# A change to a kernel

A Trainium2 kernel in raw Bass. Each change is traced through the code before it is run; then its result is given, and at the end why.

## The inputs

From the reference program:

~~~python
D_MODEL = 1024
BATCH = 1
SEQ = 2048
DEPTH = 1
DEC_BATCH = 8
DEC_SEQ = 8
PAST_LEN = 4096
PAGE_SIZE = 128
N_MIXERS = 4
W_GRP = D_MODEL // N_MIXERS
D_IN = 9 * W_GRP
LRU_HEADS = 4
LRU_HD = W_GRP // LRU_HEADS
LRU_CONV = 4
LRU_C = 8.0
SCONV_W = 3
S5_CH = 16
S5_GROUPS = W_GRP // S5_CH
S5_STATE = 64
ATT_HEADS = 4
HEAD_DIM = W_GRP // ATT_HEADS
PATTERNS = ((128, 1), (512, 4), (2048, 16))
MAX_WINDOW = 2048
Q_BLK = 128
REL_BUCKETS = 32
REL_MAX_DIST = 2048
N_GROUPS = 4
EXP_PER_GROUP = 8
N_EXPERTS = N_GROUPS * EXP_PER_GROUP
TOP_K = 2
D_EXPERT = 512
MOE_BLK = 128
EPS = 1e-6
NEG = -1e30
kernel_name = 'hybrid_parallel_groups_decode_step'
~~~

The reference program's inputs, by name, type and shape:

~~~text
x_prompt: float32 [1, 2048, 1024]
x_sample: float32 [8, 8, 1024]
c_prompt: float32 [1, 1024]
c_sample: float32 [8, 1024]
state_lru_h: float32 [1, 8, 256]
state_lru_conv: float32 [1, 8, 3, 256]
state_sconv: float32 [1, 8, 2, 256]
state_s5_re: float32 [1, 8, 16, 64]
state_s5_im: float32 [1, 8, 16, 64]
cache_win_k: float32 [1, 8, 2048, 4, 64]
cache_win_v: float32 [1, 8, 2048, 4, 64]
rel_bias: float32 [32, 4]
mod_w: float32 [1, 1024, 6144]
mod_b: float32 [1, 6144]
norm_mix: float32 [1, 1024]
norm_ffn: float32 [1, 1024]
w_in: float32 [1, 1024, 2304]
lru_conv_w: float32 [1, 4, 256]
lru_conv_b: float32 [1, 256]
lru_wa: float32 [1, 4, 64, 64]
lru_ba: float32 [1, 256]
lru_wx: float32 [1, 4, 64, 64]
lru_bx: float32 [1, 256]
lru_lambda: float32 [1, 256]
sconv_w: float32 [1, 3, 256]
s5_log_dt: float32 [1, 16]
s5_a_re: float32 [1, 16, 64]
s5_a_im: float32 [1, 16, 64]
s5_b_re: float32 [1, 16, 64, 16]
s5_b_im: float32 [1, 16, 64, 16]
s5_c_re: float32 [1, 16, 16, 64]
s5_c_im: float32 [1, 16, 16, 64]
s5_d: float32 [1, 256]
s5_glu_w: float32 [1, 256, 512]
s5_glu_b: float32 [1, 512]
q_norm: float32 [1, 64]
k_norm: float32 [1, 64]
out_norm: float32 [1, 1024]
w_out: float32 [1, 1024, 1024]
router_g_w: float32 [1, 1024, 4]
router_g_b: float32 [1, 4]
router_e_w: float32 [1, 1024, 32]
router_e_b: float32 [1, 32]
moe_w_gate: float32 [1, 32, 1024, 512]
moe_w_up: float32 [1, 32, 1024, 512]
moe_w_down: float32 [1, 32, 512, 1024]
~~~

## The kernel

This version passes the check below. Parts that the changes do not touch are left out, as marked.

~~~python
from contextlib import ExitStack
import numpy as np
import concourse.bass as bass
from concourse import mybir
F32 = mybir.dt.float32
I32 = mybir.dt.int32
ALU = mybir.AluOpType
ACT = mybir.ActivationFunctionType
AX = mybir.AxisListType
P = 128
D = 1024
KT = D // P
TP = 2048
NB, NS = 8, 8
T = TP + NB * NS
W = 256
NT = -(-T // P)
# ... lines 18 to 23 left out
GH = 8
# ... lines 25 to 34 left out
BK = 32
QB = 128
L1 = 384
# ... lines 38 to 68 left out
    for step in schedule:
# ... lines 70 to 72 left out
def build(nc, A, O):
    with ExitStack() as ctx:
        sems = {}
        def S(name):
            name = AGAIN.get(name, name)
            if name not in sems:
                sems[name] = ctx.enter_context(nc.semaphore(name))
            return sems[name]
        def linker(eng, name):
            count = [0]
            def link(ins):
                count[0] += 1
                ins.then_inc(S(name), 1)
                eng.wait_ge(S(name), count[0])
            return link
        arena = ctx.enter_context(nc.sbuf_tensor("arena", [P, 53200], F32))
        top = [0]
        def take(n, at=None):
            if at is None:
                at = top[0]
                top[0] += n
            assert at + n <= 53200, (at, n)
            return arena[:, at:at + n]
        bank = [ctx.enter_context(nc.psum_tensor(f"bank{i}", [P, 512], F32)) for i in range(8)]
# ... lines 97 to 107 left out
        lg = take(NT * 36).rearrange("p (i n) -> p i n", i=NT)
        zero = lg.rearrange("p i n -> p (i n)")[:, 0:512]
        s5_at = top[0]
# ... lines 111 to 140 left out
        tst = take(512).rearrange("p (n c) -> p n c", n=4)
        kss = take(24).rearrange("p (n h) -> p n h", n=3)
        t1 = take(1024, s5_at).rearrange("p (h k) -> p h k", h=4)
        t2 = take(2048, s5_at + 1024).rearrange("p (h k) -> p h k", h=4)
        tabc = take(3088, s5_at)
        tabs = tabc
        rbx = take(4, s5_at + 3088)
        top[0] = s5_at + 3072
        grow = take(3072).rearrange("p (n d) -> p n d", n=3)
        ts = take(2056, s5_at + 3072)
        mw = take(48).rearrange("p (n h) -> p n h", n=12)
        hsel = take(4)
        so = take(64)
        sst = take(4)
        assert top[0] <= h_at
        top[0] = h_at
        ssb = take(2048).rearrange("p (n k) -> p n k", n=4)
        pt = take(2048).rearrange("p (n k) -> p n k", n=4)
        ost = take(2 * 264).rearrange("p (n h c) -> p n h c", n=2, h=4)
# ... lines 160 to 163 left out
        qb = take(512, kc_at + 6408).rearrange("p (b n m) -> p b n m", b=NB, n=2)
# ... lines 165 to 178 left out
        osq = take(256)
        nrow = take(1024)
        assert top[0] <= m_at
# ... lines 182 to 187 stand in the diff
        halves = [(h, slice(64 * h, 64 * h + 64), slice(512 * h, 512 * h + 512)) for h in range(2)]
        mixl = take(2 * 768).rearrange("p (n k t) -> p n k t", n=2, k=6)
        ma = take(2 * 528).rearrange("p (n q h c) -> p n q h c", n=2, q=2, h=4)
# ... lines 191 to 205 left out
        pay = take(NT * 8).bitcast(I32).rearrange("p (i k w) -> p i k w", i=NT, k=2)
        payf = take(NT * 8, top[0] - NT * 8).rearrange("p (i k w) -> p i k w", i=NT, k=2)
        slot = take(24).rearrange("p (n i k) -> p n i k", n=3, k=2)
        rowi = take(NT * 2).bitcast(I32).rearrange("p (i k) -> p i k", k=2)
# ... lines 210 to 222 left out
        top[0] = s5_at
# ... lines 224 to 251 left out
        def dram(name, shape, dt=F32):
            return nc.dram_tensor(name, shape, dt).ap()
        mod_d = dram("mod_d", (9, 6144))
        z_d = dram("z_d", (12, P, T))
# ... lines 256 to 261 stand in the diff
        sk3_d = dram("sk3_d", (4, NS, L3))
        att_d = dram("att_d", (2, TP, 264))
        smp_d = dram("smp_d", (NB, 4, NS, 64))
        h2_d = dram("h2_d", (T, D))
        tok_d = dram("tok_d", (P * NBLK, 4), I32)
# ... lines 267 to 269 left out
        def tile(i):
            return ([("qkv", i)] if i < NT else []) + ([("qkn", i - 1)] if 1 <= i <= NT else []) + ([("qkt", i - 2)] if i >= 2 else [])
        SCHEDULE = [("mod",), ("norm1",), *(("z", i, c) for c in range(3) for i in range(2)), ("modp", 0),
# ... lines 273 to 275 left out
                    *zc(6, 1, 2, 3, 4), *zc(7, 0), ("s5prep", 1), *zc(7, 1, 2, 3), ("s5a", 1, 0), *zc(7, 4), *zc(8, 0), ("s5a", 1, 1),
                    *zc(8, 1), ("s5a", 1, 2), *zc(8, 2), ("s5a", 1, 3), *zc(8, 3, 4), ("s5b", 1), *zc(9, 0, 1, 2), ("s5c", 1),
                    *zc(9, 3, 4), *zc(10, 0, 1, 2), ("gluy",), *zc(10, 3, 4), ("tabl",), ("glu", 0), *zc(11, 0, 1), ("wq",), *zc(11, 2, 3, 4), ("glu", 1),
# ... lines 279 to 294 stand in the diff
            return [(f, n) for f, n in [("ao", u - 3), *pair, ("at", u - 1), ("ap", u - 2)] if 0 <= n < NU]
        VPART = ((0, 4), (4, 8), (8, 11))
        def sample(u):
            out = [("qb",)] if u == 4 else []
            if u in (28, 56):
                out.append(("so", u // 28 - 1))
            hf, n = divmod(u, 28)
            if hf < 2:
                for f, first in (("sS", 5), ("sV", 18)):
                    for p in range(2):
                        if 0 <= n - first - 6 * p < 3:
                            out.append((f, 2 * hf + p, n - first - 6 * p))
                if n == 13:
                    out += [("sB", hf), ("sE", hf)]
                if 15 <= n < 18:
                    out.append(("sT", hf, n - 15))
            return out
        def tiles(i, j):
            out = [[("pe", i - 1, 1), ("x", i - 1), ("m1", i + 1)],
                   [("m2", i + 1), ("l", i - 2), ("mx", i + 1), ("xt", i)],
# ... lines 315 to 321 left out
            if (i, j) in ((-1, 4), (9, 0)):
                out.append(("grow", int(i > 0)))
            out = [s for s in out if s[0] == "grow" or 0 <= s[1] < NT - (s[0] == "l2")]
            if (i, j) in ((-1, 4), (10, 2)):
                out.append(("growv", int(i > 0)))
            if (i, j) in ((NT, 2), (NT, 3)):
                out = [("l2", NT - 2)] + out if j == 2 else [s for s in out if s[0] != "l2"]
            if (i, j) == (7, 0):
                out.append(("rinit",))
            if (i, j) == (9, 5):
                out.append(("pre",))
# ... lines 333 to 340 left out
        ROUTE.setdefault((NT + 1, 2), []).extend([("w1",)] + [(f, 4) for f in RSTEPS] + [("ut",)])
        FIRST_ROW = 48
        for u in range(FIRST_ROW + 8 * (NT + 4)):
# ... lines 344 to 347 left out
        def batch(b):
            return range(4 * b, min(4 * b + 4, NT))
        ZN = {s[1:]: n for n, s in enumerate(s for s in SCHEDULE if s[0] == "z")}
        TILES = {"A": 10, "s5prep": 4, "s5a": 4, "s5b": 5, "s5c": 8, "outA": 5, "outB": 5, "outC": 5, "glu": 10, "qkt": 1, "tab": 7}
        base = ring_plan(SCHEDULE, TILES)
        RB = 4
        def mx(n):
            return bank[3 + n % RB][:, :]
# ... lines 356 to 358 left out
        DONE = ("s5prep", "s5b", "gluo", "outCn", "As", "outAn", "B", "outBn")
# ... lines 360 to 372 left out
        def barrier(eng):
# ... lines 374 to 380 left out
                        eng.drain().then_inc(S("cleared"), 1)
                    eng.wait_ge(S("cleared"), 1)
                    eng.sem_inc(S("second_part"), 1)
# ... lines 384 to 389 stand in the diff
            for name, before, n in signals:
                eng.wait_ge(S(name), before)
                eng.sem_inc(S(name), n)
# ... lines 393 to 399 left out
        block = ctx.enter_context(nc.Block())
        @block.sync
        def _(sp):
# ... lines 403 to 467 left out
                    sp.dma_start(O["y"][T + P:T + P + 64].rearrange("p (h d) -> p h d", h=2), zero[0:64].unsqueeze(1).broadcast_to([64, 2, 512])).then_inc(S("st_zero"), 16)
            def qkt(step, i):
                r, t0 = rows(i), i * P
# ... lines 471 to 482 stand in the diff
                barrier(sp)(step, n)
            def tabl(step):
                sp.wait_ge(S("s5_y"), 2)
# ... lines 486 to 488 left out
            def tab(step, n):
# ... lines 490 to 492 left out
                if n == 1:
                    sp.wait_ge(S("st_tab"), 16)
                    for h in range(4):
                        row = tab_d[h:h + 1]
                        sp.dma_start(sk1_d[h], row[:, 0:L1].broadcast_to([P, L1])).then_inc(S("st_skew"), 16)
                        sp.dma_start(sk2_d[h], row[:, L1:L1 + L2].broadcast_to([P, L2])).then_inc(S("st_skew"), 16)
                        sp.dma_start(sk3_d[h], row[:, L1 + L2:].broadcast_to([8, L3])).then_inc(S("st_skew"), 16)
# ... lines 500 to 526 stand in the diff
            def row_att(step, i):
                t0 = i * P
                if i >= 2:
                    sp.wait_ge(S("mrg_o"), i - 1)
                if i < NT - 1:
                    for q in range(2):
                        sp.wait_ge(S(f"st_att{q}"), 64 * (i // 4 + 1))
                    sp.dma_start(ma[:, i % 2].rearrange("p q h c -> p q (h c)"),
                                 att_d[:, t0:t0 + P].rearrange("q t c -> t q c")).then_inc(S(f"ld_ma{i % 2}"), 16)
# ... lines 536 to 555 left out
            def grows(step, own):
                if own:
                    sp.wait_ge(S("att_s"), NU)
# ... lines 559 to 573 left out
            def pre(step):
                sp.wait_ge(S("att_s"), NU)
                sp.wait_ge(S("att_pv"), NU)
                weights_of(0, None)
            def stored(step):
# ... lines 579 to 583 left out
                sp.wait_ge(S("b7_free"), B7["l", NT - 1] + 1)
                weights_of(1, None)
                for h, rr, c in halves:
                    sp.dma_start(fin[rr, 0], O["y"][TP:T, c]).then_inc(S("ld_fin"), 16)
                    g2 = mod_d[1:9, 5 * D + 512 * h:5 * D + 512 * h + 512]
                    sp.dma_start(fin[rr, 1], g2.unsqueeze(1).broadcast_to([NB, NS, 512])).then_inc(S("ld_fin"), 16)
            def moe(step):
# ... lines 591 to 597 left out
                for h, rr, c in halves:
                    sp.dma_start(fin[rr, 2], O["y"][T + P:T + P + 64, c]).then_inc(S("ld_sums"), 16)
                sp.wait_ge(S("y_fin"), 1)
                for h, rr, c in halves:
                    sp.dma_start(O["y"][TP:T, c], fin[rr, 2]).then_inc(S("st_fin"), 16)
# ... lines 603 to 607 left out
        def _(pool):
# ... lines 609 to 620 left out
            def load_xa(j):
                xa = ztile(XA, j)
                pool.dma_start(buf[5][:, 3:3 + TP], xa[:, 0:TP]).then_inc(S("ld_lru"), 16)
                pool.dma_start(buf[5][:, 3 + TP:3 + TP + 88].rearrange("p (b s) -> p b s", b=NB)[:, :, 3:11],
                               xa[:, TP:T].rearrange("p (b s) -> p b s", b=NB)).then_inc(S("ld_lru"), 16)
# ... lines 626 to 704 left out
            def bar(step, n):
# ... lines 706 to 709 left out
            def smp(step):
                def keys(b):
                    if b >= 2:
                        pool.wait_ge(S("smp_s"), b - 1)
                    pool.dma_start(kc[:, b % 2], A["kc"][b]).then_inc(S(f"ld_kc{b % 2}"), 16)
                def values(b):
# ... lines 716 to 718 left out
                    pool.dma_start(vn[0:8, b % 2], O["v"][TP + 8 * b:TP + 8 * b + 8]).then_inc(S(f"ld_vc{b % 2}"), 16)
# ... lines 720 to 744 left out
                pool.wait_ge(S("smp_exp"), 2)
# ... lines 746 to 776 left out
            def moe(step):
                def gather(n, s):
# ... lines 779 to 782 left out
                    pool.tensor_copy(tokc[:, s:s + 1].unsqueeze(1), toks[:, bass.ds(b, 1), 0:1]).then_inc(S("tok_copied"), 1)
                    pool.wait_ge(S("tok_copied"), n + 1)
                    pool.sem_inc(S("xg_turn"), 1)
                    pool.indirect_dma_start(out=xg[:, s], out_offset=None, in_=h2_d,
                                            in_offset=bass.IndirectOffsetOnAxis(ap=tokc[:, s:s + 1], axis=0)).then_inc(S(f"ld_xg{s}"), 16)
                def factors(n, s):
                    b = entry(pool, blk, n, 0, NBLK - 1)
                    pool.tensor_copy(cur[:, s:s + 1], toks[:, bass.ds(b, 1), 2:4]).then_inc(S("cur_copied"), 1)
                def add(n, s):
# ... lines 792 to 795 left out
                    pool.tensor_copy(sidx[:, s:s + 1].unsqueeze(1), toks[:, bass.ds(b, 1), 1:2]).then_inc(S("sid_copied"), 1)
# ... lines 797 to 813 left out
                pool.wait_ge(S("st_tok"), 16 * 2 * NT)
# ... lines 815 to 832 left out
        def _(act):
# ... lines 834 to 913 left out
            def lru(step, j):
# ... lines 915 to 917 left out
                for q, (dst, b) in enumerate(((buf[3], "ba"), (buf[0], "bx"))):
                    for c, (t0, w) in enumerate(CHUNKS):
                        n = base[step] + 5 * q + c
                        act.wait_ge(S("mx_full"), n + 1)
                        link(act.activation(dst[:, t0:t0 + w], mx(n)[:, 0:w], ACT.Sigmoid, bias=V(b, j)))
# ... lines 923 to 933 left out
            def s5_out(step, j):
                for g in range(GH):
                    n = base[step] + g
                    act.wait_ge(S("mx_full"), n + 1)
                    link(act.copy(buf[7 + j][:, g * NC:(g + 1) * NC], mx(n)[:, 0:NC]))
# ... lines 939 to 945 left out
            def glu(step, h):
                for m in (2 * h, 2 * h + 1):
                    for c, (t0, w) in enumerate(CHUNKS):
                        n = base[step] + 5 * (m % 2) + c
                        act.wait_ge(S("mx_full"), n + 1)
                        link(act.activation(buf[m][:, t0:t0 + w], mx(n)[:, 0:w],
# ... lines 952 to 961 left out
            def out(step):
                act.wait_ge(S("mixer_done"), done_before(step[0]))
                for c, (t0, w) in enumerate(CHUNKS):
                    n = base[step] + c
                    act.wait_ge(S("mx_full"), n + 1)
                    link(act.activation(buf[2][:, t0:t0 + w], mx(n)[:, 0:w], ACT.Ln, bias=eps_c, scale=1.0 / W))
# ... lines 968 to 970 left out
            def qkv(step, i):
# ... lines 972 to 975 left out
                link(act.copy(vst[0:r, i % 2], bank[7][HIGH if i == NT - 1 else slice(0, P), 0:256]))
# ... lines 977 to 982 left out
            def qkn(step, i):
                r = rows(i)
                act.wait_ge(S("qk_ss"), i + 1)
# ... lines 986 to 998 stand in the diff
                if n == 1:
                    for q in range(2):
                        act.wait_ge(S(f"st_v{q}"), 16 * (9 - q))
                barrier(act)(step, n)
                act.preload_act_table_set("natural_log_exp_and_others")
            def tab(step):
                for c in range(7):
                    w = min(512, L1 + L2 + L3 - 512 * c)
                    n = base[step] + c
                    act.wait_ge(S("mx_full"), n + 1)
                    link(act.copy(tabs[64:68, 512 * c:512 * c + w], mx(n)[0:4, 0:w]))
                    act.sem_inc(S(f"mx_free{n % RB}"), 1)
                act.sem_inc(S("tab_done"), 1)
            def att_exp(step, u):
                w = 128 * len(BLOCKS[u // 4][4])
                act.wait_ge(S("att_max"), u + 1)
                link(act.activation(ssb[:, u % 4, 0:w], ssb[:, u % 4, 0:w], ACT.Exp, bias=ost[:, (u // 4) % 2, u % 4, 64:65], scale=-1.0,
                                    accum_out=ost[:, (u // 4) % 2, u % 4, 65:66]))
                act.sem_inc(S("att_exp"), 1)
            def att_turned(step, u):
                if u % 2:
                    w = 128 * len(BLOCKS[u // 4][4])
# ... lines 1021 to 1023 left out
                    link(act.copy(pt[:, u % 4, 0:w], bank[2 + u % 2][:, 0:w]))
                    act.sem_inc(S("att_ptA"), 1)
            def smp_exp(step, hf):
                act.wait_ge(S("smp_max"), hf + 1)
                link(act.activation(spp, sss, ACT.Exp, bias=sst[:, 1:2], accum_out=sst[:, 2:3]))
                act.sem_inc(S("smp_exp"), 1)
            def smp_turned(step, hf, q):
                act.wait_ge(S("smp_pT"), 3 * hf + q + 1)
                w = 4 if q < 2 else 2
                link(act.copy(spt[:, 4 * q:4 * q + w], bank[5 + q][:, 0:P * w].rearrange("p (n m) -> p n m", m=P)))
                if q == 2:
                    link(act.copy(spt[0:8, 10], bank[7][0:8, 2 * P:3 * P]))
                act.sem_inc(S("smp_pt"), 1)
            def mrg_exp(step, i):
                if i < NT - 1:
# ... lines 1039 to 1056 left out
            def own_half(step, i, q):
                if i == NT - 1 and q == 0:
                    act.wait_ge(S("prj_mm"), 2 * i + 2)
                    act.wait_ge(S(f"st_x1{i % 2}"), 16 * (i // 2))
                    link(act.copy(x1[LOW, i % 2, 512:1024], bank[6][HIGH]))
# ... lines 1062 to 1089 left out
            def logits_out(step, i):
                act.wait_ge(S("b7_full"), B7[step] + 1)
                link(act.copy(lg[:, i], bank[7][:, 0:36]))
# ... lines 1093 to 1099 left out
            def ranks(step, b):
# ... lines 1101 to 1104 left out
                for q in range(2):
                    link(act.copy(rk[:, q, 0:n], bank[7][:, P * q:P * q + 32 * n].rearrange("p (i e) -> p i e", i=n)))
                act.sem_inc(S("b7_free"), 1)
                act.sem_inc(S("rt_mm"), 1)
            def moe(step):
                act.wait_ge(S("route_done"), 1)
                def xt_half(n, s):
                    act.wait_ge(S("xT_mm"), n * 2 + 2)
                    act.copy(xgT[:, s, 4:8], bank[1][:, :].rearrange("p (k t) -> p k t", k=4)).then_inc(S("xtA"), 1)
# ... lines 1114 to 1124 left out
                def out(n, s):
# ... lines 1126 to 1129 left out
                    with act.If(entry(act, two, n) > 0):
                        ready()
                        act.copy(yb[:, s, 512:1024], bank[5][:, :]).then_inc(S("yA"), 1)
                    with act.Else():
                        ready()
                        act.copy(yb[LOW, s, 512:1024], bank[5][HIGH, :]).then_inc(S("yA"), 1)
# ... lines 1136 to 1151 left out
                silu(0)
                xt_half(1, 1)
                act.wait_ge(S("ld_g2"), 16)
# ... lines 1155 to 1161 stand in the diff
        def _(dve):
            link = linker(dve, "dve_own")
            TT, STT, TS = dve.tensor_tensor, dve.scalar_tensor_tensor, dve.tensor_scalar
            def bc(ap, w):
                return ap.unsqueeze(2).broadcast_to([ap.shape[0], ap.shape[1], w])
            def s5par(step):
                ar, ai, ldt, stp, ex, ang, mag, co, si, abr, abi, zr, zi, m8, t1, t2 = (s5p[:, n] for n in range(16))
# ... lines 1169 to 1174 left out
                def reduce_angle(dst, shift):
                    link(TS(dst, ang, shift, None, ALU.add))
                    link(TS(mag, dst, float(0.5 / np.pi), 12582912.0, ALU.mult, ALU.add))
                    link(TS(mag, mag, 12582912.0, None, ALU.subtract))
                    link(STT(dst, mag, -6.28125, dst, ALU.mult, ALU.add))
                    link(STT(dst, mag, float(-(2 * np.pi - 6.28125)), dst, ALU.mult, ALU.add))
                    link(TS(dst, dst, 3.1415925, -3.1415925, ALU.min, ALU.max))
                reduce_angle(t1, 0.0)
# ... lines 1183 to 1205 left out
                link(TT(t1, ar, ar, ALU.mult))
                link(TT(t2, ai, ai, ALU.mult))
                link(TT(t1, t1, t2, ALU.add))
                link(dve.reciprocal(t1, t1))
# ... lines 1210 to 1212 left out
                link(TT(zr, zr, t1, ALU.mult))
# ... lines 1214 to 1216 left out
                link(TT(zi, zi, t1, ALU.mult))
# ... lines 1218 to 1248 left out
            def mod_rows(p):
                dve.wait_ge(S("rows_zero"), 1)
                dve.wait_ge(S("mod_mm"), p + 1)
                for h in range(2):
                    rr = slice(64 * h, 64 * h + 9)
# ... lines 1254 to 1264 left out
            def modp(step, p):
                dve.wait_ge(S(f"ld_modb{p}"), 64)
                dve.wait_ge(S("modp_mm"), p + 1)
                for h in range(4):
                    rr = slice(32 * h, 32 * h + 9)
# ... lines 1270 to 1361 left out
            def sconv(step, j):
                pp, ps = buf[6], buf[6][:, 2 + TP:2 + TP + 80].rearrange("p (b s) -> p b s", b=NB)
# ... lines 1364 to 1398 left out
            def s5prep(step, j):
                X, Y, CX, CY = (s5b[:, n, GH * j:GH * j + GH] for n in range(4))
                gs = slice(GH * j, GH * j + GH)
                t1 = buf[3][:, 0:128].rearrange("p (g c) -> p g c", g=GH)
# ... lines 1403 to 1448 left out
            def s5_turn(step, j):
# ... lines 1450 to 1456 left out
                for q in range(4):
                    n = b0 + q
                    dve.wait_ge(S("mx_full"), n + 1)
                    g2 = slice(2 * q, 2 * q + 2)
                    link(TT(tmp[:, g2], mx(n)[:, :].rearrange("p (g n) -> p g n", g=2), st[:, g2], ALU.mult))
# ... lines 1462 to 1470 left out
                link(TT(sj, mx(n)[:, 0:64].rearrange("p (g b) -> p g b", g=GH), bc(pwi[:, CL, gs], NB), ALU.mult))
# ... lines 1472 to 1490 left out
            def out(step):
                row = {"outAn": 0, "outBn": 2, "outCn": 4}[step[0]]
# ... lines 1493 to 1519 left out
            def att_max(step, u):
                ps = BLOCKS[u // 4][0]
                w = 128 * len(BLOCKS[u // 4][4])
# ... lines 1523 to 1528 stand in the diff
                    dve.wait_ge(S("att_pT"), u - 3)
                dve.wait_ge(S("att_s"), u + 1)
                m = ost[:, (u // 4) % 2, u % 4, 64:65]
                link(dve.tensor_tensor_reduce(out=ssb[:, u % 4, 0:w], in0=bank[u % 2][:, 0:w], in1=tab[:, tab.shape[1] - w:],
                                              scale=-1.0, scalar=3e38, op0=ALU.add, op1=ALU.min, accum_out=m))
                dve.sem_inc(S("att_max"), 1)
            def att_turned(step, u):
                if u % 2 == 0:
                    w = 128 * len(BLOCKS[u // 4][4])
# ... lines 1538 to 1542 left out
            def att_out(step, u):
                if u % 4 == 3:
                    bk = u // 4
                    dve.wait_ge(S("att_pv"), u + 1)
# ... lines 1547 to 1553 stand in the diff
                        rr = slice(64 * hx, 64 * hx + 64)
                        link(dve.tensor_copy(qb[rr, :, hp, 8 * (2 * hp + hx):8 * (2 * hp + hx) + 8],
                                             qkT[rr, hp, TP:T].rearrange("p (b s) -> p b s", b=NB)))
                dve.sem_inc(S("qb_ready"), 1)
            def smp_max(step, hf):
# ... lines 1559 to 1561 left out
                if hf:
                    dve.wait_ge(S("smp_exp"), 1)
# ... lines 1564 to 1588 left out
            def mrg_max(step, i):
                if i == NT - 1:
# ... lines 1591 to 1598 left out
            def mrg_sum(step, i):
# ... lines 1600 to 1603 left out
                if i < NT - 1:
# ... lines 1605 to 1629 left out
            def prj_gate(step, i, q):
# ... lines 1631 to 1638 left out
                else:
                    dve.wait_ge(S("prj_mm"), 2 * i + 1 + (q or i == NT - 1))
# ... lines 1641 to 1663 left out
            def route_group(step, b):
# ... lines 1665 to 1675 left out
                dve.wait_ge(S("b7_free"), B7["l" if batch(b)[-1] == NT - 1 else "l2", batch(b)[-1]] + 1)
# ... lines 1677 to 1765 left out
            def moe(step):
# ... lines 1767 to 1785 left out
                def out(n, s):
                    def scaled(rr):
# ... lines 1788 to 1791 left out
                        TT(yb[rr, s, 0:512], bank[4][rr, :], fac[rr, 0:512], ALU.mult).then_inc(S("yH"), 1)
                        dve.wait_ge(S("yA"), n + 1)
                        TT(yb[rr, s, 512:1024], yb[rr, s, 512:1024], fac[rr, 512:1024], ALU.mult).then_inc(S("yV"), 1)
# ... lines 1795 to 1817 left out
            run({"modp": modp, "s5par": s5par, "norm1": norm1, "Ac": conv, "Ap": lru, "As": scan, "B": sconv, "s5tab": s5tab,
                 "s5prep": s5prep, "s5a": s5_in, "s5b": s5_turn, "gluy": gluy, "gluo": gluo, "outAn": out, "outBn": out, "outCn": out,
                 "qkv": qkv, "qkn": qkn, "bar": barrier(dve),
# ... lines 1821 to 1824 left out
        def _(pe):
            mm = pe.matmul
# ... lines 1827 to 1849 left out
            def sums(c):
# ... lines 1851 to 1854 left out
                mm(bank[SUMB[c]][:, 0:w], ones, ssum[:, c % 2, 0:w], start=True, stop=True).then_inc(S("norm1_mm"), 1)
# ... lines 1856 to 1885 left out
            def lru(step, j):
                pe.wait_ge(S("lru_y"), j + 1)
                pe.wait_ge(S("ld_gatew"), 16)
                for q in range(2):
                    for c, (t0, w) in enumerate(CHUNKS):
                        n = base[step] + 5 * q + c
                        mx_take(pe, n)
                        mm(mx(n)[:, 0:w], gatew[:, 2 * q + j, :], buf[4 * (j + 1)][:, t0:t0 + w], start=True, stop=True).then_inc(S("mx_full"), 1)
# ... lines 1894 to 1912 left out
            def s5_in(step, j, h):
# ... lines 1914 to 1917 left out
                for m in range(2):
                    for q, e in enumerate((emat, emat2)):
                        n = base[step] + 2 * m + q
                        mx_take(pe, n)
                        mm(mx(n)[:, 0:NC], e[:, 2 * h + m, :], ub[:, 2 * h + m, :], start=True, stop=True).then_inc(S("mx_full"), 1)
            def s5_turn(step, j):
# ... lines 1924 to 1926 left out
                for q in range(4):
                    n = base[step] + q
                    mx_take(pe, n)
                    mm(mx(n), jmat, gg[:, 2 * q:2 * q + 2, :], start=True, stop=True).then_inc(S("mx_full"), 1)
                n = base[step] + 4
                mx_take(pe, n)
                mm(mx(n)[:, 0:64], jmat, hb[:, :, NCP:NC], start=True, stop=True).then_inc(S("mx_full"), 1)
            def s5_out(step, j):
# ... lines 1935 to 1938 left out
                for g in range(GH):
                    n = base[step] + g
                    mx_take(pe, n)
                    mm(mx(n)[:, 0:NC], toep[:, g, :], ub[:, g, :], start=True, stop=False)
                    mm(mx(n)[:, 0:NC], ff[:, g, 1:CL + 1, :], hb[:, g, :], start=False, stop=True).then_inc(S("mx_full"), 1)
            def glu(step, h):
# ... lines 1945 to 1948 left out
                for m in (2 * h, 2 * h + 1):
                    for c, (t0, w) in enumerate(CHUNKS):
                        n = base[step] + 5 * (m % 2) + c
                        mx_take(pe, n)
                        for k in range(2):
                            ins = mm(mx(n)[:, 0:w], gw[:, k, m * P:(m + 1) * P], buf[4 + k][:, t0:t0 + w], start=(k == 0), stop=(k == 1))
                        ins.then_inc(S("mx_full"), 1)
            def out(step):
                pe.wait_ge(S("out_sq"), OUTN[step[0]])
                for c, (t0, w) in enumerate(CHUNKS):
                    n = base[step] + c
                    mx_take(pe, n)
                    for j in range(2):
                        ins = mm(mx(n)[:, 0:w], ones, buf[SQRS[step[0][3]][j]][:, t0:t0 + w], start=(j == 0), stop=(j == 1))
                    ins.then_inc(S("mx_full"), 1)
            def qkv(step, i):
# ... lines 1965 to 1970 left out
                if i == NT - 1:
                    pe.wait_ge(S("v_free"), i)
                    for k in range(KT):
                        mm(bank[i % 3][LOW], hT[:, k, t0:t0 + r], wqkv[:, k, 0:512], start=(k == 0), stop=(k == KT - 1), tile_position=(0, 0))
                        ins = mm(bank[7][HIGH, 0:256], hT[:, k, t0:t0 + r], wqkv[:, k, 512:768], start=(k == 0), stop=(k == KT - 1),
# ... lines 1976 to 1978 left out
                for k in range(KT):
                    mm(bank[i % 3][0:r], hT[:, k, t0:t0 + r], wqkv[:, k, 0:512], start=(k == 0), stop=(k == KT - 1))
                if i >= 1:
                    pe.wait_ge(S("v_free"), i)
                for k in range(KT):
                    ins = mm(bank[7][0:r, 0:256], hT[:, k, t0:t0 + r], wqkv[:, k, 512:768], start=(k == 0), stop=(k == KT - 1))
                ins.then_inc(S("v_mm"), 1)
            def qkt(step, i):
# ... lines 1987 to 1990 left out
                for q in range(4):
                    ins = pe.transpose(mx(n)[:, q * P:q * P + r], qks[0:r, i % 3, q * P:(q + 1) * P], ident[0:r, 0:r])
                ins.then_inc(S("mx_full"), 1)
            def tab(step):
                pe.wait_ge(S("ld_tab"), 32)
                for c in range(7):
                    w = min(512, L1 + L2 + L3 - 512 * c)
                    n = base[step] + c
# ... lines 1999 to 2012 stand in the diff
                if u >= 2:
                    pe.wait_ge(S("att_ptA" if u % 2 else "att_ptV"), u // 2)
                for c in range(len(vt)):
                    ins = pe.transpose(bank[2 + u % 2][:, c * P:(c + 1) * P], ssb[:, u % 4, c * P:(c + 1) * P], ident)
                ins.then_inc(S("att_pT"), 1)
            def att_pv(step, u):
                ps, n, q, k, vt = BLOCKS[u // 4]
                h, bk = u % 4, u // 4
                v = v2 if ps else v1
                pe.wait_ge(S("att_ptA" if u % 2 else "att_ptV"), u // 2 + 1)
                if h == 0 and bk:
                    pe.wait_ge(S("att_o"), bk)
                for c, t in enumerate(vt):
                    ins = mm(bank[4][:, 64 * h:64 * h + 64], pt[:, u % 4, c * P:(c + 1) * P], v[:, t, 64 * h:64 * h + 64],
                             start=(c == 0), stop=(c == len(vt) - 1))
                ins.then_inc(S("att_pv"), 1)
            def smp_scores(step, pair, c):
                hf, p = divmod(pair, 2)
                two = [(b, slice(32 * (b % 4), 32 * (b % 4) + 32)) for b in (2 * pair, 2 * pair + 1)]
                if c == 0:
                    for b, rr in two:
# ... lines 2034 to 2040 left out
                for hp in range(2):
                    for b, rr in two:
                        mm(bank[5 + c][rr, 0:w], qb[:, b, hp, :], kc[:, b % 2, hp, c0:c0 + w], start=(hp == 0), stop=(hp == 1),
                           tile_position=(0, rr.start))
# ... lines 2045 to 2051 stand in the diff
            def smp_turn(step, hf, q):
                pe.wait_ge(S("smp_exp"), hf + 1)
                for c in range(4 if q < 2 else 2):
                    ins = pe.transpose(bank[5 + q][:, c * P:(c + 1) * P], spp[:, (4 * q + c) * P:(4 * q + c + 1) * P], ident)
# ... lines 2056 to 2058 left out
            def smp_pv(step, pair, part):
                hf = pair // 2
                two = [(b, slice(32 * (b % 4), 32 * (b % 4) + 32)) for b in (2 * pair, 2 * pair + 1)]
                if part == 0:
                    pe.wait_ge(S("smp_pt"), 3 * hf + 3)
                    for b, rr in two:
                        pe.wait_ge(S(f"ld_vc{b % 2}"), 32 * (b // 2 + 1))
                for c in range(*VPART[part]):
                    for b, rr in two:
                        if c < 10:
                            mm(bank[7][rr, 0:256], spt[:, c, rr], vc[:, b % 2, c, :], start=(c == 0), stop=False, tile_position=(0, rr.start))
                        else:
                            mm(bank[7][rr, 0:256], spt[0:8, 10, rr], vn[0:8, b % 2], start=False, stop=True,
                               tile_position=(0, rr.start)).then_inc(S("smp_pv"), 1)
# ... lines 2073 to 2082 left out
            def own_prj(i, part):
# ... lines 2084 to 2088 left out
                for k in (2 * part, 2 * part + 1):
                    l = mixl[:, i % 2, k, LOW] if k < 6 else odt[:, i % 2, k - 6, LOW]
                    one = mm(bank[5][LOW], l, wo[:, k, 0:512], start=(k == 0), stop=(k == KT - 1), tile_position=(0, 0))
                    two = mm(bank[6][HIGH], l, wo[:, k, 512:1024], start=(k == 0), stop=(k == KT - 1), tile_position=(0, HB))
# ... lines 2093 to 2095 left out
            def prj(step, i, q, part):
                r = rows(i)
                if i == NT - 1:
# ... lines 2099 to 2110 left out
                for k in (2 * part, 2 * part + 1):
                    l = mixl[:, i % 2, k, 0:r] if k < 6 else odt[:, i % 2, k - 6, 0:r]
                    ins = mm(bank[5 + q][0:r], l, wo[:, k, 512 * q:512 * q + 512], start=(k == 0), stop=(k == KT - 1))
# ... lines 2114 to 2123 left out
            def logits(step, i):
# ... lines 2125 to 2136 left out
                mm(bank[7][0:r, 0:36], ones[0:1, 0:r], rb[0:1, :], start=False, stop=True).then_inc(S("b7_full"), 1)
            def logits_out(step, i):
                pe.wait_ge(S("b7_free"), B7[step])
                mm(bank[7][:, 0:36], lgT[0:HB + 37], fold[0:HB + 37], start=True, stop=True).then_inc(S("b7_full"), 1)
            def ranks(step, b):
# ... lines 2142 to 2147 left out
                mm(bank[7][:, P:P + 32 * n], ones, mf, start=True, stop=True).then_inc(S("b7_full"), 1)
            def units(step):
                pe.wait_ge(S("ut_ready"), 1)
                pe.wait_ge(S("prj_free"), 2 * NT)
# ... lines 2152 to 2238 left out
            run({"modp": modp, "norm1": norm1, "z": z, "A": lru, "s5prep": s5prep, "s5a": s5_in, "s5b": s5_turn, "s5c": s5_out,
                 "glu": glu, "outA": out, "outB": out, "outC": out, "qkv": qkv, "qkt": qkt, "bar": barrier(pe),
# ... lines 2241 to 2258 left out
        out.append(np.concatenate([oh, add[None]], axis=0))
# ... lines 2260 to 2345 left out
~~~

## The check

Each version is built for the chip and then run in the instruction-level simulator with its race detector on. The run must end, and the outputs must be finite and agree with the reference within bounds. A version can fail by a data race, a semaphore race, a deadlock, NaN or inf, wrong values, a read of memory that it has not written, or a refusal by the build. The simulator fills memory that was never written with NaN and refuses most reads of bytes that still belong to an earlier tile.

## Change 1, to the kernel above

~~~diff
--- before.py
+++ after.py
@@ -182,6 +182,7 @@
         top[0] = m_at
         qkT = take(4 * T).rearrange("p (n t) -> p n t", n=4)
         v1 = take(4096).rearrange("p (b c) -> p b c", b=16)
+        t1raw = v1[:, 12:16]
         v2 = take(4096).rearrange("p (b c) -> p b c", b=16)
         grow_s = take(3072, m_at).rearrange("p (n d) -> p n d", n=3)
         fin = take(1536, m_at).rearrange("p (n d) -> p n d", n=3)
@@ -256,6 +257,7 @@
         y5_d = dram("y5_d", (2, P, T))
         mix_d = dram("mix_d", (6, P, T))
         qkT_d = dram("qkT_d", (4, P, T))
+        key_d = dram("key_d", (P, 2 * TP))
         tab_d = dram("tab_d", (4, L1 + L2 + L3))
         sk1_d = dram("sk1_d", (4, P, L1))
         sk2_d = dram("sk2_d", (4, P, L2))
@@ -279,16 +281,15 @@
                     ("gluo",), ("sqC",), *tile(0), *tile(1), ("tab",), ("outC",), ("Ac", 0), *tile(2), ("outCn",), ("A", 0), ("Aw", 0), ("Ac", 1),
                     *tile(3), ("tabs", 0), ("Ap", 0), ("As", 0), *tile(4), *tile(5), ("A", 1), ("Aw", 1), *tile(6), ("tabs", 1), ("Ap", 1), ("As", 1), *tile(7),
                     ("sqA",), ("B", 0), *tile(8), ("outA",), ("outAn",), *tile(9), ("tabs", 2), ("B", 1), *tile(10), ("sqB",), *tile(11), ("outB",),
-                    ("outBn",), *tile(12), *tile(13), ("ldq", 0), *tile(14), ("ldq", 1), *tile(15), ("ldq", 2), *tile(16), *tile(17), *tile(18),
+                    ("outBn",), *tile(12), *tile(13), ("ldq", 0), *tile(14), ("ldq", 1), ("t1p",), *tile(15), ("ldq", 2), *tile(16), *tile(17), *tile(18),
                     ("bar", 1), ("ldq", 4), ("ldq", 3), ("smp",)]
         BLOCKS = []
         for c in range(4):
             for n in range(4 * c, 4 * c + 4):
                 k0 = max(n - 1, 0)
-                BLOCKS.append((0, c, slice(n * QB, (n + 1) * QB), slice(k0 * QB, (n + 1) * QB), range(k0, n + 1)))
+                BLOCKS.append((0, c, n, k0, range(k0, n + 1)))
             for r in range(4):
-                BLOCKS.append((1, c, slice(r + 4 * QB * c, r + 4 * (QB * (c + 1) - 1) + 1, 4),
-                               slice(r, r + 4 * (QB * (c + 1) - 1) + 1, 4), range(4 * r, 4 * r + c + 1)))
+                BLOCKS.append((1, c, r, c, range(4 * r, 4 * r + c + 1)))
         NU = 4 * len(BLOCKS)
         def unit(u):
             pair = [("au", u), ("au", u + 1)] if u % 2 == 0 else []
@@ -384,6 +385,26 @@
             return f
         def rows(i):
             return min(P, T - i * P)
+        kT = qkT[:, 2:4].rearrange("p n t -> p (n t)")
+        kT_d = key_d.rearrange("p (c m) -> p c m", c=8)
+        kT_p = kT[:, 0:2 * TP].rearrange("p (r n m) -> p r n m", r=4, n=2)
+        kT_s = kT[:, 2 * TP:2 * T].rearrange("p (n t) -> p n t", n=2)
+        def queries(rr, n, block):
+            ps, c, b, k, vt = BLOCKS[block]
+            if ps:
+                return qkT[rr, n, b + 4 * QB * c:b + 4 * (QB * (c + 1) - 1) + 1:4]
+            return qkT[rr, n, QB * b:QB * b + QB]
+        def keys(rr, n, block):
+            ps, c, b, k, vt = BLOCKS[block]
+            x = kT_p[rr, :, n]
+            if ps:
+                return x[:, b, 0:QB * (c + 1)]
+            return x[:, :, BK * k:BK * b + BK].rearrange("p r (b m) -> p b r m", m=BK)
+        def att_rows(block):
+            ps, c, b, k, vt = BLOCKS[block]
+            if ps:
+                return att_d[1, 4 * QB * c:4 * QB * (c + 1)].rearrange("(m r) x -> r m x", r=4)[b]
+            return att_d[0, QB * b:QB * b + QB]
         def entry(eng, row, n, lo=0, hi=1):
             return eng.value_load(row[0:1, bass.ds(n, 1)], min_val=lo, max_val=hi)
         def skipped(eng, signals):
@@ -471,12 +492,17 @@
                 sp.wait_ge(S("qk_ready"), i + 1)
                 sp.dma_start(O["k"][t0:t0 + r], qks[0:r, i % 3, 256:512]).then_inc(S(f"st_k{i % 3}"), 16)
                 sp.wait_ge(S("qkT_ready"), i + 1)
-                sp.dma_start(qkT_d[:, :, t0:t0 + r].rearrange("n p t -> p n t"), tst[:, :, 0:r]).then_inc(S("st_qkT"), 16)
+                if i < NT - 1:
+                    sp.dma_start(qkT_d[0:2, :, t0:t0 + r].rearrange("n p t -> p n t"), tst[:, 0:2]).then_inc(S("st_qkT"), 16)
+                    sp.dma_start(kT_d[:, :, BK * i:BK * i + BK],
+                                 tst[:, 2:4].rearrange("p n t -> p (n t)").rearrange("p (c m) -> p c m", c=8)).then_inc(S("st_qkT"), 16)
+                else:
+                    sp.dma_start(qkT_d[:, :, t0:t0 + r].rearrange("n p t -> p n t"), tst[:, :, 0:r]).then_inc(S("st_qkT"), 16)
             def bar(step, n):
                 if n == 1:
                     for q in range(3):
                         sp.wait_ge(S(f"st_k{q}"), 16 * len(range(q, NT, 3)))
-                    sp.wait_ge(S("st_qkT"), 16 * NT)
+                    sp.wait_ge(S("st_qkT"), 32 * (NT - 1) + 16)
                     sp.wait_ge(S("st_zero"), 32)
                     for q in range(2):
                         sp.wait_ge(S(f"st_mod{q}"), 64)
@@ -500,27 +526,31 @@
                 if n == 2:
                     sp.wait_ge(S("st_skew"), 16 * 12)
                     for h in range(4):
-                        sp.dma_start(t1[:, h, :], bass.AP(tensor=sk1_d.tensor, offset=h * P * L1 + 127, ap=[[L1 - 1, P], [1, 256]])).then_inc(S("ld_t1"), 16)
                         sp.dma_start(t2[:, h, :], bass.AP(tensor=sk2_d.tensor, offset=h * P * L2 + 127, ap=[[L2 - 1, P], [1, 512]])).then_inc(S("ld_t1"), 16)
             def ldq(step, c):
                 t0, w = CHUNKS[c]
                 if c == 0:
                     sp.wait_ge(S("st_mixd"), 16 * 6)
-                sp.wait_ge(S("st_qkT"), 16 * min(4 * c + 4, NT))
-                sp.dma_start(qkT[:, :, t0:t0 + w], qkT_d[:, :, t0:t0 + w].rearrange("n p t -> p n t")).then_inc(S(f"ld_q{c}"), 16)
+                    for h in range(4):
+                        sp.dma_start(t1raw[:, h, :], bass.AP(tensor=sk1_d.tensor, offset=h * P * L1 + 127, ap=[[L1 - 1, P], [1, 256]])).then_inc(S("ld_t1"), 16)
+                sp.wait_ge(S("st_qkT"), 32 * min(4 * c + 4, NT - 1) + 16 * (c == 4))
+                sp.dma_start(qkT[:, 0:2, t0:t0 + w], qkT_d[0:2, :, t0:t0 + w].rearrange("n p t -> p n t")).then_inc(S(f"ld_q{c}"), 16)
+                if c == 4:
+                    sp.dma_start(kT_s, qkT_d[2:4, :, t0:t0 + w].rearrange("n p t -> p n t")).then_inc(S(f"ld_q{c}"), 16)
                 if c < 4:
                     for q in range(2):
                         sp.wait_ge(S(f"st_v{q}"), 16 * (2 * c + 2))
                     v = O["v"][t0:t0 + w]
-                    sp.dma_start(v1[:, 4 * c:4 * c + 4], v.rearrange("(b p) c -> p b c", p=P)).then_inc(S(f"ld_q{c}"), 16)
+                    sp.dma_start(kT[:, 0:2 * TP].rearrange("p (c m) -> p c m", c=8)[:, :, QB * c:QB * c + QB],
+                                 kT_d[:, :, QB * c:QB * c + QB]).then_inc(S(f"ld_q{c}"), 16)
+                    for r in range(4):
+                        sp.dma_start(v1[BK * r:BK * r + BK, 4 * c:4 * c + 4], v.rearrange("(b m r) c -> r m b c", m=BK, r=4)[r]).then_inc(S(f"ld_q{c}"), 16)
                     sp.dma_start(v2.rearrange("p (r n) c -> p r n c", n=4)[:, :, c], v.rearrange("(p r) c -> p r c", r=4)).then_inc(S(f"ld_q{c}"), 16)
             def att_out(step, u):
                 if u % 4 == 3:
                     bk = u // 4
-                    ps, c, q, k, vt = BLOCKS[bk]
                     sp.wait_ge(S("att_o"), bk + 1)
-                    dst = att_d[ps, q].rearrange("t (h c) -> t h c", h=4)
-                    sp.dma_start(dst, ost[:, bk % 2]).then_inc(S(f"st_att{bk % 2}"), 16)
+                    sp.dma_start(att_rows(bk), ost[:, bk % 2].rearrange("p h c -> p (h c)")).then_inc(S(f"st_att{bk % 2}"), 16)
             def smp_out(step, hf):
                 sp.wait_ge(S("smp_o"), hf + 1)
                 sp.dma_start(smp_d[4 * hf:4 * hf + 4].rearrange("b h s c -> (b h s) c"), so).then_inc(S("st_smp"), 16)
@@ -986,13 +1016,23 @@
                 link(act.activation(kss[0:r, i % 3], kss[0:r, i % 3], ACT.Ln, bias=eps_c[0:r], scale=1.0 / 64))
                 link(act.activation(kss[0:r, i % 3], kss[0:r, i % 3], ACT.Exp, scale=-0.5))
                 act.sem_inc(S("qk_sqrt"), 1)
+            def bias_order(step):
+                act.wait_ge(S("ld_t1"), 16 * 8)
+                link(act.copy(t1.rearrange("p h (b r m) -> p (h b) r m", b=2, r=4),
+                              t1raw.rearrange("p h (b m r) -> p (h b) r m", b=2, r=4)))
+                act.sem_inc(S("t1_ready"), 1)
             def qkt(step, i):
                 r = rows(i)
                 n = base[step]
                 act.wait_ge(S("mx_full"), n + 1)
                 if i:
-                    act.wait_ge(S("st_qkT"), 16 * i)
-                link(act.copy(tst[:, :, 0:r], mx(n).rearrange("p (n t) -> p n t", n=4)[:, :, 0:r]))
+                    act.wait_ge(S("st_qkT"), 32 * i)
+                if i < NT - 1:
+                    link(act.copy(tst[:, 0:2], mx(n)[:, 0:256].rearrange("p (n t) -> p n t", n=2)))
+                    link(act.copy(tst[:, 2:4].rearrange("p n t -> p (n t)").rearrange("p (r n m) -> p n r m", r=4, n=2),
+                                  mx(n)[:, 256:512].rearrange("p (n m r) -> p n r m", n=2, r=4)))
+                else:
+                    link(act.copy(tst[:, :, 0:r], mx(n).rearrange("p (n t) -> p n t", n=4)[:, :, 0:r]))
                 act.sem_inc(S(f"mx_free{n % RB}"), 1)
                 act.sem_inc(S("qkT_ready"), 1)
             def bar(step, n):
@@ -1155,7 +1195,7 @@
                 groups(act, body)
             run({"mod": mod, "s5par": s5par, "norm1": norm1, "z": z, "A": lru, "Aw": decay, "s5c": s5_out, "gluy": gluy,
                  "glu": glu, "sqA": out_sq, "sqB": out_sq, "sqC": out_sq, "outA": out, "outB": out, "outC": out, "qkv": qkv, "qkn": qkn,
-                 "qkt": qkt, "bar": bar, "tab": tab, "au": att_exp, "at": att_turned, "sE": smp_exp, "sT": smp_turned,
+                 "t1p": bias_order, "qkt": qkt, "bar": bar, "tab": tab, "au": att_exp, "at": att_turned, "sE": smp_exp, "sT": smp_turned,
                  "m1": mrg_exp, "m2": mrg_rstd, "mo": mrg_turned, "pe": own_half, "x": x1_squares, "t": h2_turned, "l": logits, "l2": logits_out,
                  "re": gate_exp, "rk": ranks, "moe": moe})
         @block.vector
@@ -1523,6 +1563,7 @@
                 tab = (t2 if ps else t1)[:, u % 4]
                 if u == 0:
                     dve.wait_ge(S("ld_t1"), 16 * 8)
+                    dve.wait_ge(S("t1_ready"), 1)
                 if u % 4 == 0 and u >= 8:
                     dve.wait_ge(S(f"st_att{(u // 4) % 2}"), 16 * (u // 8))
                 if u >= 4:
@@ -1547,7 +1588,7 @@
                     link(dve.tensor_copy(ost[:, bk % 2, :, 0:64], bank[4][:, 0:256].rearrange("p (h c) -> p h c", h=4)))
                     dve.sem_inc(S("att_o"), 1)
             def sample_queries(step):
-                dve.wait_ge(S("ld_q4"), 16)
+                dve.wait_ge(S("ld_q4"), 32)
                 link(dve.memset(qb, 0.0))
                 for hp in range(2):
                     for hx in range(2):
@@ -1999,14 +2040,14 @@
                     mx_take(pe, n)
                     mm(mx(n)[0:4, 0:w], rbx[0:33], tabc[0:33, 512 * c:512 * c + w], start=True, stop=True).then_inc(S("mx_full"), 1)
             def att_scores(step, u):
-                ps, c, q, k, vt = BLOCKS[u // 4]
+                ps, c, b, k, vt = BLOCKS[u // 4]
                 h = u % 4
                 rr = slice(64 * (h % 2), 64 * (h % 2) + 64)
                 if u % 32 == 0:
-                    pe.wait_ge(S(f"ld_q{c}"), 48)
+                    pe.wait_ge(S(f"ld_q{c}"), 16 * 7)
                 if u >= 2:
                     pe.wait_ge(S("att_max"), u - 1)
-                mm(bank[u % 2][:, 0:128 * len(vt)], qkT[rr, h // 2, q], qkT[rr, 2 + h // 2, k], start=True, stop=True).then_inc(S("att_s"), 1)
+                mm(bank[u % 2][:, 0:128 * len(vt)], queries(rr, h // 2, u // 4), keys(rr, h // 2, u // 4), start=True, stop=True).then_inc(S("att_s"), 1)
             def att_turn(step, u):
                 vt = BLOCKS[u // 4][4]
                 pe.wait_ge(S("att_exp"), u + 1)
@@ -2045,7 +2086,7 @@
                 if c == 2:
                     for hp in range(2):
                         for b, rr in two:
-                            ins = mm(bank[7][rr, 256:264], qb[:, b, hp, :], qkT[:, 2 + hp, TP + 8 * b:TP + 8 * b + 8],
+                            ins = mm(bank[7][rr, 256:264], qb[:, b, hp, :], kT_s[:, hp, 8 * b:8 * b + 8],
                                      start=(hp == 0), stop=(hp == 1), tile_position=(0, rr.start))
                             if hp:
                                 ins.then_inc(S("smp_s"), 1)
~~~

### Trace

**Step 1. Hunks in order.**
- `t1raw = v1[:, 12:16]`: a [P, 4, 256] alias of SBUF that `v1` owns.
- `key_d` [128, 4096] added in DRAM.
- SCHEDULE gains `("t1p",)` after `("ldq", 1)`. BLOCKS now holds indices instead of slices.
- Views `kT`, `kT_d`, `kT_p`, `kT_s`; helpers `queries`, `keys`, `att_rows`.
- SP `qkt`: two stores per full tile. The `st_qkT` total changes in `bar` and `ldq`.
- SP `tab` drops the t1 loads and `ldq` 0 loads `t1raw`. `ldq` splits q, k and v1, so `ld_q{c}` changes. `att_out` uses `att_rows`.
- ACT: `bias_order` (`t1_ready`); `qkt` copies keys permuted into `tst`.
- DVE: waits on `t1_ready`, and `ld_q4` becomes 32. PE: waits 16*7 and reads through the new views.

**Step 2. Key layout from PSUM to DRAM.** Within a tile, token = 4m+r. ACT reads `mx(n)[:, 256:512]` as `(n m r) -> n r m`: steps 128, 1, 4, counts 2, 4, 32. It writes `tst[:, 2:4]` as `(r n m)`: r*64 + n*32 + m. SP reads those 256 columns as `(c m)` with c=8, m=32, so c = 2r+n. The target `kT_d[:, :, 32i:32i+32]` has rows of 512. Tile 0 fills m 0..31, tile 7 fills 224..255, tile 15 fills 480..511. Tile 16 (64 rows) takes the else branch, with keys going to `qkT_d[2:4]` at 2048..2111. Reading PSUM as fp32 at element-aligned addresses is legal on ScalarE. Every key is stored once.

**Step 3. Key layout in SBUF.** `kT` is 2*2112 = 4224 columns and its first 4096 are read as `(c m)`, c=8. `ldq` c writes `[:, :, 128c:128c+128]` in each of 8 rows: 0..127 for c=0, 384..511 for c=3. `kT_p` is `(r n m)`, so row 2r+n matches. `kT_s` is columns 4096..4223, disjoint from the rest. PE reads `kT_s[:, hp, 8b:8b+8]`; the source is `qkT_d[2:4]` in `n p t` order, so b=7 reads 56..63. `sample_queries` reads only `qkT[rr, hp]` with hp 0 or 1, which `qkT[:, 0:2, t0:t0+w]` fills. Matched.

**Step 4. Scores.** Local pattern, n=0: k0=0, keys `[64, 1, 4, 32]`, output 128 columns. n=5: k=4, m 128..191, viewed `b r m` = 2, 4, 32, output 256. n=15: m 448..511. Column b*128 + r*32 + m holds token 4m+r of block b. Does the moving operand have too many dims? Partition plus three free dims is what the 4-D layout described by the Trainium skill's "SBUF — State Buffer" can carry, and dim 0 alone steps partitions; it closes. Strided pattern, c=3, r=2: keys `x[:, 2, 0:512]` are tokens 2, 6, ..., 2046, in the old slice's order; queries start at 1538 with step 4, as before. 512 columns fit one bank.

**Step 5. Values and probabilities.** The transposed local probabilities have key position r*32+m on the partitions. The four loads write `v1[32r:32r+32, 4c:4c+4]` from `"(b m r) c -> r m b c"`[r], shape [32, 4, 256], token 128b+4m+r: the same permutation. `v2` and its strided keys are unchanged. `att_pv` still unpacks five fields and uses only `ps` and `vt`, so the new BLOCKS contents do not harm it.

**Step 6. Bias.** `t1raw` columns are `(b m r)` per head, and the copy writes `(b r m)`. Both views merge h and b: head step 256 = 2*128. Each is [P, 8, 4, 32], 1024 elements. `tab[:, tab.shape[1] - w:]` with w=128 picks b=1, the current block, already permuted. Max and row sum do not depend on key order, so values hold.

**Step 7. Bias timing.** `ld_t1` gets 64 from t2 in `tab` 2 and 64 from `t1raw` in `ldq` 0; ACT waits 16*8 = 128, the full total, so no partial fill passes. SP met `st_skew` in `tab` 2, before `ldq` 0. Does ACT's write to `t1` meet the earlier `tabc`/`tabs` contents? PE's reads ended before `mx_full`, ACT waited for it, and SP waited `st_tab` 16 before issuing the loads ACT waits on. DVE waits `t1_ready` at u=0. `ldq` 0 precedes `t1p` and waits on earlier mixer stores, so no wait points backwards.

**Step 8. Reuse of `v1[:, 12:16]`.** It is written at `ldq` 0, read at `t1p`, and overwritten at `ldq` 3. ACT's `link` waits for the copy, ACT then enters `("bar", 1)`, and SP issues `ldq` 3 after that bar. The full handshake is left out, but printed `barrier` lines show a drain, `cleared` and a wait before the second part. Was anything older alive in this slice? `ldq` 0 also writes `v2[:, 0]` immediately above, and waits `st_mixd` 96 after every mixer step. The exact layout of `buf` is left out, so a leftover tenant cannot be excluded, though no printed line shows one. The same applies to key columns such as 3584..3711, now written at `ldq` 0 after that wait.

**Step 9. `st_qkT`.** Tiles 0..15 give 32 each and tile 16 gives 16, total 528. `bar` waits 32*16+16 = 528. `ldq` 0, 1, 2 wait 128, 256, 384; c=3 waits 512; c=4 waits 528. Could a later tile supply part of 128? ACT waits 32*i before refilling `tst`, and SP's stores of tile i follow `qkT_ready` i+1, so tile i's stores cannot exist before both stores of tile i-1 have landed. At i=1 that is 32, at i=16 it is 512. This satisfies the Trainium skill's "DMA: Bandwidth & Descriptors" rule that only the full count proves landing, and protects both halves of `tst`.

**Step 10. `ld_q` counts.** For c<4: one q, one k, four v1, one v2, seven DMAs = 112 = 16*7. For c=4: two = 32. BLOCKS gives 8 blocks per c, 32 units, so u=0, 32, 64, 96 wait on c=0..3. Strided keys for c=3 use all chunks, earlier ones already awaited. PE at u=0 may run while `ldq` 3 lands, but it reads m 0..31 and the load writes 384..511 of each row: disjoint bytes.

**Step 11. Output rows.** `ost[:, bk % 2]` flattened is 4*66 = 264. `att_rows` gives [128, 264]: for ps=1, row 512c+4m+b matches the query token. One DMA per block, four per parity per c, gives 64, matching `64 * (i // 4 + 1)`.

**Step 12. Names and budget.** `keys(b)` in Pool's `smp` is local and does not shadow PE's use. `t1p` is in ACT's table only; `ldq` and `sqA` likewise sit with few engines. One semaphore is added; the total in use cannot be formed from the printed lines.

**Step 13. Weighing.** No printed access disagrees with its layout or count. The riskiest new access is `t1raw` inside `v1[:, 12:16]`: its load is covered by `st_mixd` 96, its read by `ld_t1` 128, and its reuse by `("bar", 1)`. The remaining doubt is unprinted tenancy and the semaphore total. The forecast is a pass.

Verdict before the run: it passes the check (chance of passing: 82 in 100).

### Result

The version passed the check. It also gave the right result on a Trainium2 chip.

## Why change 1 passed

A near version failed with a data race:

~~~text
RaceCondition: Single-core race (core 0)
WRITE(arena) without proper synchronization with prior op WRITE(arena) that updates ld_t1 to 112, but this WRITE only waited on ld_t1 >= 0. The prior op is SDMA packets on HWDGE queue of SP (qSPDynamicHW) engines 0,1,2,3,4,5,6,7,8,9,10,11,12,13,14,15 (#104 on engine 0).
Prior Instruction I-197 :  SP DMACopy out=[dt.float32@arena_set+6121:[[53200, 128], [1, 256]]] in=[dt.float32@sk1_d_set+147583:[[383, 128], [1, 256]]] queue=qSPDynamicHW mode=Copy oob_is_err=True cce_op=AluOpType.bypass single_packet=False ant_dge_precooked=True  update:S[ld_t1]+=16
[cut]
~~~

From that version to this one:

~~~diff
--- before.py
+++ after.py
@@ -149,5 +149,4 @@
         grow = take(3072).rearrange("p (n d) -> p n d", n=3)
         ts = take(2056, s5_at + 3072)
-        t1raw = take(1024, s5_at + 3072).rearrange("p (h k) -> p h k", h=4)
         mw = take(48).rearrange("p (n h) -> p n h", n=12)
         hsel = take(4)
@@ -184,4 +183,5 @@
         qkT = take(4 * T).rearrange("p (n t) -> p n t", n=4)
         v1 = take(4096).rearrange("p (b c) -> p b c", b=16)
+        t1raw = v1[:, 12:16]
         v2 = take(4096).rearrange("p (b c) -> p b c", b=16)
         grow_s = take(3072, m_at).rearrange("p (n d) -> p n d", n=3)
@@ -282,5 +282,5 @@
                     *tile(3), ("tabs", 0), ("Ap", 0), ("As", 0), *tile(4), *tile(5), ("A", 1), ("Aw", 1), *tile(6), ("tabs", 1), ("Ap", 1), ("As", 1), *tile(7),
                     ("sqA",), ("B", 0), *tile(8), ("outA",), ("outAn",), *tile(9), ("tabs", 2), ("B", 1), *tile(10), ("sqB",), *tile(11), ("outB",),
-                    ("outBn",), *tile(12), ("t1p",), *tile(13), ("ldq", 0), *tile(14), ("ldq", 1), *tile(15), ("ldq", 2), *tile(16), *tile(17), *tile(18),
+                    ("outBn",), *tile(12), *tile(13), ("ldq", 0), *tile(14), ("ldq", 1), ("t1p",), *tile(15), ("ldq", 2), *tile(16), *tile(17), *tile(18),
                     ("bar", 1), ("ldq", 4), ("ldq", 3), ("smp",)]
         BLOCKS = []
@@ -527,5 +527,4 @@
                     sp.wait_ge(S("st_skew"), 16 * 12)
                     for h in range(4):
-                        sp.dma_start(t1raw[:, h, :], bass.AP(tensor=sk1_d.tensor, offset=h * P * L1 + 127, ap=[[L1 - 1, P], [1, 256]])).then_inc(S("ld_t1"), 16)
                         sp.dma_start(t2[:, h, :], bass.AP(tensor=sk2_d.tensor, offset=h * P * L2 + 127, ap=[[L2 - 1, P], [1, 512]])).then_inc(S("ld_t1"), 16)
             def ldq(step, c):
@@ -533,4 +532,6 @@
                 if c == 0:
                     sp.wait_ge(S("st_mixd"), 16 * 6)
+                    for h in range(4):
+                        sp.dma_start(t1raw[:, h, :], bass.AP(tensor=sk1_d.tensor, offset=h * P * L1 + 127, ap=[[L1 - 1, P], [1, 256]])).then_inc(S("ld_t1"), 16)
                 sp.wait_ge(S("st_qkT"), 32 * min(4 * c + 4, NT - 1) + 16 * (c == 4))
                 sp.dma_start(qkT[:, 0:2, t0:t0 + w], qkT_d[0:2, :, t0:t0 + w].rearrange("n p t -> p n t")).then_inc(S(f"ld_q{c}"), 16)
~~~

The easiest place to break was the storage of `t1raw` from its load until `bias_order` copies it. The code's rule is that an early load needs bytes no other writer still uses.

The near version put `t1raw` at `s5_at + 3072`, the start of both `grow` and `ts`, and loaded it in `tab` 2. I-197 is head 3: 147583 = 3·128·384 + 127. Being the seventh of eight interleaved loads, it brings `ld_t1` to 112. A later arena write waited only on `ld_t1 >= 0`. That writer is unnamed; likely it is a use of the scratch shared with `ts`.

The passing version places it in `v1[:, 12:16]` and loads it in `ldq` 0, after `sp.wait_ge(S("st_mixd"), 16 * 6)`. `bias_order` waits for 16·8 = 128, the full total, and its `link` waits for the copy. The slice is next refilled by `ldq` 3, behind `("bar", 1)`. `t1_ready` holds the first `att_max` until the reordered bias exists. The hunks changed placement, load point and copy point together, so no run separates them.

The full count matters by the DMA skill page: only it proves that all data landed. The chip's right result was reported separately from the simulator pass.

The trace in hindsight. The forecast was right. Step 8 decided it, with step 7's counts: `st_mixd` 96 before the load, `ld_t1` 128 before the copy, `("bar", 1)` before `ldq` 3. Recounts agree: `st_qkT` 32·16 + 16 = 528, `ld_q` 7·16 = 112, `st_att` 4·16 = 64.

Steps 8 and 12 rested on left-out lines: the layout of `buf`, the body of `barrier` and the semaphore total. The pass settles the doubt about an older tenant as far as the race detector sees it, and shows that the build accepted the added semaphore. The near run shows step 8's tenancy question was the right one.

To carry over. When a reordering adds a staging buffer over existing storage, list every user of those bytes from the DMA's issue to the last read, and find the wait that separates each from the load and from the refill.
